# A change to a kernel

A Trainium2 kernel in Tile for eight cores. Each change is traced through the code before it is run; then its result is given, and at the end why.

## The inputs

From the reference program:

~~~python
D_MODEL = 1024
BATCH = 1
SEQ = 256
DEPTH = 2
CTX_LEN = 256
GRID_W = 64
N_MIXERS = 2
FFN_DIM = 2816
N_FOURIER_GROUPS = 4
FOURIER_GROUP_DIM = D_MODEL // N_FOURIER_GROUPS
RET_HEADS = 4
RET_QK_DIM = D_MODEL // RET_HEADS
RET_V_DIM = 2 * D_MODEL // RET_HEADS
RET_QK_TOTAL = RET_HEADS * RET_QK_DIM
RET_V_TOTAL = RET_HEADS * RET_V_DIM
RET_IN_DIM = 2 * RET_QK_TOTAL + 2 * RET_V_TOTAL
RET_CHUNK = 128
ROPE_BASE = 10000.0
N_MOD = 9
NORM_EPS = 1e-6
N_FOURIER_LAYERS = (DEPTH + N_MIXERS - 1) // N_MIXERS
N_RET_LAYERS = DEPTH // N_MIXERS
kernel_name = "hybrid_fourier_retention_prefix_dit"
_drawn_inputs = setup_float32
def setup_float32(seed: int = 0) -> dict:
    key = jax.random.key(0)
    ks = jax.random.split(key, 16)
    f32 = jnp.float32
    base_rate = -np.log(1.0 - 2.0 ** (-5.0 - np.arange(RET_HEADS, dtype=np.float32)))
    base_rate = jnp.asarray(base_rate, dtype=f32)
    return {
        "x": jax.random.normal(ks[0], (BATCH, SEQ, D_MODEL), f32),
        "c": jax.random.normal(ks[1], (BATCH, D_MODEL), f32),
        "ctx": jax.random.normal(ks[2], (BATCH, CTX_LEN, D_MODEL), f32),
        "c_ctx": jax.random.normal(ks[3], (D_MODEL,), f32),
        "ada_w": jax.random.normal(ks[4], (DEPTH, D_MODEL, N_MOD * D_MODEL), f32) * (0.5 * D_MODEL ** -0.5),
        "ada_b": jax.random.normal(ks[5], (DEPTH, N_MOD * D_MODEL), f32) * 0.01,
        "norm_g": 1.0 + 0.02 * jax.random.normal(ks[6], (DEPTH, 3, D_MODEL), f32),
        "final_g": 1.0 + 0.02 * jax.random.normal(ks[7], (D_MODEL,), f32),
        "ffn_w_gate": jax.random.normal(ks[8], (DEPTH, 2, D_MODEL, FFN_DIM), f32) * D_MODEL ** -0.5,
        "ffn_w_up": jax.random.normal(ks[9], (DEPTH, 2, D_MODEL, FFN_DIM), f32) * D_MODEL ** -0.5,
        "ffn_w_down": jax.random.normal(ks[10], (DEPTH, 2, FFN_DIM, D_MODEL), f32) * FFN_DIM ** -0.5,
        "four_w": jax.random.normal(ks[11], (N_FOURIER_LAYERS, D_MODEL, D_MODEL), f32) * D_MODEL ** -0.5,
        "four_b": jax.random.normal(ks[12], (N_FOURIER_LAYERS, D_MODEL), f32) * 0.01,
        "ret_w_in": jax.random.normal(ks[13], (N_RET_LAYERS, D_MODEL, RET_IN_DIM), f32) * D_MODEL ** -0.5,
        "ret_w_out": jax.random.normal(ks[14], (N_RET_LAYERS, RET_V_TOTAL, D_MODEL), f32) * RET_V_TOTAL ** -0.5,
        "ret_decay": base_rate * (1.0 + 0.05 * jax.random.normal(ks[15], (N_RET_LAYERS, 2, RET_HEADS), f32)),
    }
def setup_float32(seed=0):
    import zlib
    import numpy as np
    out = dict(_drawn_inputs(seed))
    spreads = {}
    factors = {'ada_b': 3.777, 'norm_g': 5.184, 'final_g': 7.761, 'four_b': 40.283}
    for name, (base, spread) in spreads.items():
        noise = np.random.default_rng([zlib.crc32(name.encode()), seed]).standard_normal(out[name].shape)
        drawn = base * np.exp(spread * noise) if base else spread * noise
        out[name] = __import__('jax').numpy.asarray(drawn.astype(out[name].dtype))
    for name, factor in factors.items():
        out[name] = (out[name] * factor).astype(out[name].dtype)
    return out
def setup_inputs():
    return {k: jnp.asarray(v).astype(jnp.bfloat16) for k, v in setup_float32(0).items()}
~~~

## The kernel

This version passes the check below. Parts that the changes do not touch are left out, as marked.

~~~python
import math
import numpy as np
import ml_dtypes
import concourse.bass as bass
from concourse import mybir
BF = mybir.dt.bfloat16
F32 = mybir.dt.float32
U16 = mybir.dt.uint16
I32 = mybir.dt.int32
ALU = mybir.AluOpType
ACT = mybir.ActivationFunctionType
AX = mybir.AxisListType
ALLC = ("core_a", "core_b", "hbm")
GROUPS = [list(range(8))]
EPS = 1e-6
RS_WINDOW = 5.0
AG_WINDOW = 1.6
def input_shard_spec():
    return {
        "c": (None, ALLC),
        "c_ctx": (ALLC,),
        "ada_w": (None, ALLC, None),
# ... lines 23 to 46 left out
    def __init__(self, s, t0, n, tag, name):
        self.s, self.t0, self.n, self.tag, self.name = s, t0, n, tag, name
        self.nh = n // 128
        self.pay = n + 2 + 2 * self.nh
def kernel(tc, ins, outs):
    with tc.manual_schedule(
        engines={
            mybir.EngineType.PE,
            mybir.EngineType.DVE,
            mybir.EngineType.Activation,
            mybir.EngineType.SP,
        }
    ):
        emit(tc, ins, outs)
def emit(tc, ins, outs):
# ... lines 62 to 65 left out
    L = Str(0, 0, 256, "0", "lat")
    C = Str(1, 0, 256, "1", "ctx")
    H = [Str(0, 128, 128, "h0", "lat"), Str(0, 0, 128, "h1", "ctx")]
# ... lines 69 to 74 left out
    ):
        NCST = 128 + 2 * 512 + 512
        cst = wp.tile([128, NCST], BF, name="cst")
        rows0 = wp.tile([24, 128], BF, name="rows0")
        rows = wp.tile([32, 128], BF, name="rows")
        cpt = wp.tile([128, 2], BF, name="cpt")
        xn = [wp.tile([128, 2, 1024], BF, name=f"xn{s}", tag=f"xw{s}") for s in range(2)]
        xin = [wp.tile([128, 2, 128], BF, name=f"xin{s}") for s in range(2)]
        wg = [[wp.tile([128, 8, 352], BF, name=f"wg{l}{j}", tag="wg", bufs=2) for j in range(2)] for l in range(2)]
        wu = [[wp.tile([128, 8, 352], BF, name=f"wu{l}{j}", tag="wu", bufs=2) for j in range(2)] for l in range(2)]
        wd = [[wp.tile([128, 3, 1024], BF, name=f"wd{l}{j}", tag="wd", bufs=2) for j in range(2)] for l in range(2)]
        wf = wp.tile([128, 8, 128], BF, name="wf")
        scr = wp.tile([128, 2, 512], F32, tag="xw0", name="scr0")
        scr2 = wp.tile([128, 2, 512], F32, tag="xw1", name="scr2")
        wvo = wp.tile([128, 8, 256], BF, tag="xw0", name="wvo")
        wo = wp.tile([128, 2, 1024], BF, tag="xw1", name="wo")
        dec = wp.tile([128, 2], BF, name="dec")
        ADA = {"0": (0, 0, 2), "A": (0, 2, 5), "B": (0, 5, 9), "C": (1, 0, 6), "D": (1, 6, 8), "E": (1, 8, 9)}
        adk0 = wp.tile([128, 2 * 1024], BF, name="adk0")
        adkA = wp.tile([128, 3 * 1024], BF, tag="wr", name="adkA")
        adkB = wp.tile([128, 4 * 1024], BF, tag="adk", name="adkB")
        adkC = wp.tile([128, 6 * 1024], BF, tag="wr", name="adkC")
        adkD = wp.tile([128, 3 * 1024], BF, tag="adk", name="adkD")
        wr = wp.tile([128, 8, 4, 256], BF, tag="wr", name="wr")
# ... lines 99 to 106 left out
        def load(out_ap, in_ap, dep=None):
            i = nc.sync.dma_start(out=out_ap, in_=in_ap)
            if dep is not None:
                tc.add_manual_dep(i.ins, dep.ins.name, sync_dep, reason="load window")
            return i
        Q = []
        def put(us, out_ap, in_ap):
            Q.append((us, out_ap, in_ap))
        def pump(dep, budget):
            while Q and Q[0][0] <= budget:
                us, o_, i_ = Q.pop(0)
                load(o_, i_, dep)
                dep = None
                budget -= us
        def put_ada(g):
            l, m0, m1 = ADA[g]
            for m in range(m0, m1):
                put(0.78, adk[g][:, (m - m0) * 1024 : (m - m0 + 1) * 1024], ins["ada_w"][l][:, m * 1024 : m * 1024 + 1024])
        def put_gu(l, j, which):
            w, name = ((wg, "ffn_w_gate"), (wu, "ffn_w_up"))[which]
            src = ins[name][l, j].rearrange("(k p) f -> p k f", p=128)
            for h in range(2):
                put(1.07, w[l][j][:, 4 * h : 4 * h + 4, :], src[:, 4 * h : 4 * h + 4, :])
        def put_down(l, j):
            src = ins["ffn_w_down"][l, j]
            for k in range(2):
                put(0.78, wd[l][j][:, k, :], src[128 * k : 128 * k + 128, :])
            put(0.59, wd[l][j][0:96, 2, :], src[256:352, :])
        def put_x(s):
            src = ins[("x", "ctx")[s]][0].rearrange("(t p) d -> p t d", p=128)
            for h in range(2):
                put(0.78, xn[s][:, h, :], src[:, h, :])
        blank = wp.tile([128, 256], BF, name="blank")
        nc.vector.memset(blank[:], 0.0)
        rows_zero = wp.tile([128, 1], BF, name="rows_zero")
# ... lines 142 to 145 left out
        dummy = wp.tile([128, 1], BF, name="dummy")
# ... lines 147 to 157 left out
        ones = wp.tile([128, 1], BF, name="ones")
        nc.vector.memset(ones[:], 1.0)
        zero = wp.tile([128, 1], BF, name="zero")
        nc.vector.memset(zero[:], 0.0)
        dif = wp.tile([128, 2, 256], BF, name="dif")
# ... lines 163 to 166 left out
        def warm(n, pool=pm, tag="m"):
            ps = pool.tile([128, 256], F32, tag=tag, name="ps_warm")
            for _ in range(n):
                nc.tensor.matmul(ps[:], blank[:, 0:128], blank[:], skip_group_check=True)
        st = {}
        rowT = wp.tile([128, 32], F32, name="rowT")
        xT = [wp.tile([128, 256], F32, name=f"xT{s}") for s in range(2)]
        mod = wp.tile([128, 2, 9, 2], F32, name="mod")
        gsc = wp.tile([128, 2, 3, 2], F32, name="gsc")
        shb = wp.tile([128, 2, 3, 2], BF, name="shb")
        def finish_mod(l, m):
            j, kind = divmod(m, 3)
            if kind == 0:
                nc.vector.tensor_copy(shb[:, l, j, :], mod[:, l, m, :])
            elif kind == 1:
                g = rowT[:, 18 + 3 * l + j : 19 + 3 * l + j]
                nc.vector.tensor_scalar(gsc[:, l, j, :], mod[:, l, m, :], 1.0, g, ALU.add, ALU.mult)
            elif j != 1:
                nc.vector.tensor_scalar(mod[:, l, m, :], mod[:, l, m, :], 0.5, None, ALU.mult)
        def ada_matmuls(g, ps=None, ms=None):
            l, m0, m1 = ADA[g]
            n = m1 - m0
            if ps is None:
                pool, tag = (pgu, "g") if g == "C" else (pm, "m")
                ps = pool.tile([128, 8, n, 2], F32, tag=tag, name="ps_adk")
            for m in ms or range(n):
                for r in range(8):
                    c0 = m * 1024 + r * 128
                    nc.tensor.matmul(ps[:, r, m, :], adk[g][:, c0 : c0 + 128], cps[:])
            return ps
        def ada_copy(g, ps):
            l, m0, m1 = ADA[g]
            n = m1 - m0
            raw = ap_.tile([128, 8, n * 4], U16, tag="adas", name="adas", bufs=1)
            i = nc.vector.tensor_copy(raw[:].bitcast(F32), ps[:].rearrange("p r m s -> p r (m s)"))
            return raw, i
        def exchange(raw, rec, stream, **pattern):
            with tc.collective(replica_groups=GROUPS, shared_outs=[rec], sems=1, stream=stream) as cc:
                (recv,) = cc.sems
                inc = cc.remote_dma_broadcast_einops(rec, raw, remote_sem=recv, **pattern)
                cc.wait_inc(recv, inc, acquire=[rec])
        GATHER = dict(repeat="R p f -> S p R f")
        A2A = dict(rearrange="R p S f -> S p R f")
        def ada_partial(g, ps=None):
            raw, i = ada_copy(g, ada_matmuls(g) if ps is None else ps)
            rec = ap_.tile(list(raw.shape), U16, tag="adar", name="adar", bufs=1)
            exchange(raw[:], rec[:], "ada", **A2A)
            return rec
        def ada_steps(g, rec):
            l, m0, m1 = ADA[g]
            n = m1 - m0
            tot = ap_.tile([128, n, 2], F32, tag="adat", name="adat", bufs=1)
# ... lines 219 to 229 left out
        def ada_finish(g, rec):
            for f in ada_steps(g, rec):
                f()
        def ev_tile(S):
            return ap_.tile([128, 8, S.pay], U16, bufs=2 if S.n == 256 else 1, tag=f"every{S.tag}", name="every")
        def broadcast(S, raw):
            e = ev_tile(S)
            exchange(raw[:], e[:], S.name, **GATHER)
            return e[:].bitcast(BF)
        def all_to_all(S, send, dep, w=RS_WINDOW):
            rec = ap_.tile([128, 8, S.n], BF, bufs=1, tag=f"rec{S.tag[-1]}", name="rec")
            exchange(send[:], rec[:], S.name, **A2A)
            pump(dep, w)
            return rec
        class Gather:
            def __init__(self, S, l, j, both=False, split=False, dve=False):
                self.S, self.split = S, split
                s, x = S.s, xT[S.s][:, S.t0 : S.t0 + S.n]
                self.raw = ap_.tile([128, S.pay], U16, tag=f"pay{S.tag}", name="pay")
                pay = self.raw[:].bitcast(BF)
                self.sq = ap_.tile([128, S.n], BF, tag=f"sq{S.tag}", name="sq")
                nc.vector.tensor_copy(pay[:, S.n : S.n + 2], shb[:, l, j, 0:2] if both else shb[:, l, j, s : s + 1].to_broadcast([128, 2]))
                if not dve:
                    nc.scalar.activation(out=self.sq[:], in_=x, func=ACT.Square)
                self.dep = nc.vector.tensor_scalar(pay[:, 0 : S.n], x, gsc[:, l, j, s : s + 1], None, ALU.mult)
                if dve:
                    nc.vector.tensor_tensor(self.sq[:], x, x, ALU.mult)
                if split:
                    self.ev = ap_.tile(
                        [128, 8, S.n + 2], U16, bufs=2 if S.n == 256 else 1, tag=f"every{S.tag}", name="every"
                    )
                    exchange(self.raw[:, 0 : S.n + 2], self.ev[:], S.name, **GATHER)
            def send(self, w):
                S = self.S
                ps = pm.tile([128, S.nh], F32, tag="m", name="ps_ssq")
                for h in range(S.nh):
                    nc.tensor.matmul(ps[:, h : h + 1], self.sq[:, 128 * h : 128 * h + 128], ones[:])
                if self.split:
                    ssq = ap_.tile([128, 2 * S.nh], U16, tag=f"ssq{S.tag}", name="ssq")
                    dep = nc.vector.tensor_scalar(ssq[:].bitcast(F32), ps[:], 128.0 * EPS, None, ALU.add)
                    rec = ap_.tile([128, 8, 2 * S.nh], U16, tag=f"ssr{S.tag}", name="ssr")
                    exchange(ssq[:], rec[:], "ssq" + S.name, **GATHER)
                    st["ssq", S.tag] = rec
                    pump(dep, w)
                    return self.ev[:].bitcast(BF)
                dep = nc.vector.tensor_scalar(
                    self.raw[:, S.n + 2 :].bitcast(F32), ps[:], 128.0 * EPS, None, ALU.add
                )
                e = broadcast(S, self.raw)
                pump(dep, w)
                return e
        def rsqrt_steps(outs_, x, n, tag):
            w = ap_.tile([128, 3, n], F32, tag=f"rs{tag}", name="rs")
            y, t, p = w[:, 0, :], w[:, 1, :], w[:, 2, :]
            def a():
                nc.vector.tensor_scalar(y.bitcast(I32), x.bitcast(I32), -0.5, 1597463007.0, ALU.mult, ALU.add)
            def b():
                if n <= 2:
                    for h in range(n):
                        c = slice(h, h + 1)
                        nc.vector.scalar_tensor_tensor(t[:, c], y[:, c], x[:, c], y[:, c], ALU.mult, ALU.mult)
                else:
                    nc.vector.tensor_tensor(t, y, y, ALU.mult)
                    nc.vector.tensor_tensor(t, t, x, ALU.mult)
            def c():
                nc.vector.scalar_tensor_tensor(p, t, -10.0 / 3.0, t, ALU.add, ALU.mult)
            def d():
                for o_ in outs_:
                    nc.vector.scalar_tensor_tensor(o_, p, 5.0, y, ALU.add, ALU.mult)
            return a, b, c, d
        def rsqrt(outs_, x, n, tag):
            for f in rsqrt_steps(outs_, x, n, tag):
                f()
        def ssq_total(S, ev):
            q = ap_.tile([128, S.nh], F32, tag=f"q{S.tag}", name="q")
            rec = st.pop(("ssq", S.tag), None)
            src = ev[:, :, S.n + 2 :] if rec is None else rec[:]
            src = src.bitcast(F32).rearrange("p r h -> p h r")
            nc.vector.tensor_reduce(q[:], src, AX.X, ALU.add)
            return q
        def inv_rms(S, q, f32=False, bf=True):
            r = ap_.tile([128, S.nh], F32, tag=f"r{S.tag}", name="r") if f32 else None
            rb = ap_.tile([128, S.nh], BF, tag=f"rb{S.tag}", name="rb") if bf else None
            rsqrt([t[:] for t in (rb, r) if t is not None], q[:], S.nh, S.tag)
            return r, rb
        def rms_rows(S, rb, pool=pm, tag="m"):
            rr = ap_.tile([128, S.n + 1], F32, tag=f"rr{S.tag}", bufs=1, name="rr")
            nc.vector.memset(rr[:, S.n : S.n + 1], 1.0)
            ps = pool.tile([128, S.n], F32, tag=tag, name="ps_r")
            for h in range(S.nh):
                nc.tensor.matmul(
                    ps[:, 128 * h : 128 * h + 128], rb[:, h : h + 1].to_broadcast([128, 128]), ident
                )
            nc.scalar.copy(rr[:, 0 : S.n], ps[:])
            return rr
        FT = ((0, 128), (128, 128), (256, 96))
        def proj(ps, w, ev, n, ks=range(8)):
            for k in ks:
                nc.tensor.matmul(ps, w(k), ev[:, k, 0:n], start=k == 0, stop=k == 7)
        def run(hooks, *key):
            if hooks and key in hooks:
                hooks[key]()
        def ffn_in(S, l, j, ev, hooks=None, rb=None, gates_first=False):
            n = S.n
            a = ap_.tile([128, 3, n], BF, tag=f"a{S.tag}", bufs=1, name="a")
            rr = None
            early = rb is not None
            if rb is None:
                rb = inv_rms(S, ssq_total(S, ev))[1]
            pgs, pus = {}, {}
            def gate(i, ks=range(8)):
                f0, fn = FT[i]
                if i not in pgs:
                    pool, tag = (pdn, "d") if i == 2 and gates_first else (pgu, "g")
                    pgs[i] = pool.tile([128, n + 1], F32, tag=tag, name="pg")
                proj(pgs[i][0:fn, :], lambda k: wg[l][j][:, k, f0 : f0 + fn], ev, n + 1, ks)
            def up(i):
                f0, fn = FT[i]
                pus[i] = pgu.tile([128, n + 1], F32, tag="u", name="pu")
                proj(pus[i][0:fn, :], lambda k: wu[l][j][:, k, f0 : f0 + fn], ev, n + 1)
            sgs, tus = {}, {}
            def product(i):
                fn = FT[i][1]
                nc.vector.scalar_tensor_tensor(
                    a[0:fn, i, :], tus[i][0:fn, 0:n], tus[i][0:fn, n : n + 1], sgs[i][0:fn, :], ALU.add, ALU.mult
                )
            def silu(i):
                fn = FT[i][1]
                tg = ap_.tile([128, n + 1], F32, tag=f"tg{n}", name="tg")
                sgs[i] = ap_.tile([128, n], BF, tag=f"sg{n}", name="sg", bufs=3)
                nc.vector.tensor_tensor(tg[0:fn, :], pgs[i][0:fn, :], rr[0:fn, :], ALU.mult)
                nc.scalar.activation(
                    out=sgs[i][0:fn, :], in_=tg[0:fn, 0:n], func=ACT.Silu, bias=tg[0:fn, n : n + 1]
                )
            if gates_first:
                for ks in (range(4), range(4, 8)):
                    for i in range(3):
                        gate(i, ks)
            for i, (f0, fn) in enumerate(FT):
                if i not in pgs:
                    gate(i)
                run(hooks, "p", i)
                if i == 0 and (n == 256 or early):
                    rr = rms_rows(S, rb)
                run(hooks, "g", i)
                up(i)
                if i == 0 and not (n == 256 or early):
                    rr = rms_rows(S, rb)
                run(hooks, "m", i)
                if i not in sgs:
                    silu(i)
                if i == 0 and gates_first:
                    silu(1)
                run(hooks, "s", i)
                if n < 256 and i == 1:
                    product(0)
                tu = ap_.tile([128, n + 1], F32, tag=f"tu{n}", name="tu")
                nc.vector.tensor_tensor(tu[0:fn, :], pus[i][0:fn, :], rr[0:fn, :], ALU.mult)
                run(hooks, "t", i)
                tus[i] = tu
                if n == 256:
                    product(i)
                elif i == 1:
                    product(1)
                run(hooks, "a", i)
                if i == 0 and gates_first:
                    silu(2)
            if n < 256:
                product(2)
            run(hooks, "end")
            return a
        def ffn_out(S, l, j, a, hooks=None, late=False, fast=False):
            n = S.n
            send = ap_.tile([128, 8, n], BF, tag=f"send{S.tag[-1]}", name="send", bufs=1)
            cp = [pdn.tile([128, 2, n], F32, tag="d", name="pd") for q in range(2)]
            cp += [pgu.tile([128, 2, n], F32, tag=t, name="pd") for t in "gu"]
            last = pgu.tile([128, n], F32, tag="g", name="pd") if fast else cp[3][:, 1, :]
            def mm(q, e, i, order=None):
                d = 2 * q + e
                f0, fn = FT[i]
                nc.tensor.matmul(
                    last[:] if q == 3 and e else cp[q][:, e, :],
                    wd[l][j][0:fn, i, 128 * d : 128 * d + 128],
                    a[0:fn, i, :],
                    start=order == 0,
                    stop=order == 1,
                    skip_group_check=True,
                )
            for q in range(3 if n == 256 else 4):
                for e in range(2):
                    mm(q, e, 0, 0 if e == 0 else None)
                    mm(q, e, 1)
                if q == 1:
                    run(hooks, "o", 0)
            for q in range(3):
                for e in range(2):
                    mm(q, e, 2, 1 if e else None)
                if q == 0:
                    run(hooks, "o", 4)
                if (q == 1) != late:
                    nc.vector.tensor_copy(send[:, 2 * q : 2 * q + 2, :], cp[q][:])
                else:
                    nc.scalar.copy(send[:, 2 * q : 2 * q + 2, :], cp[q][:])
                if q == 1:
                    run(hooks, "o", 1)
            run(hooks, "o", 2)
            for e in range(2):
                for i in range(3 if n == 256 else 0):
                    if fast:
                        mm(3, e, i, 0 if i == 0 else 1 if i == 2 else None)
                    else:
                        mm(3, e, i, 0 if e + i == 0 else 1 if e + i == 3 else None)
            if n < 256:
                for e in range(2):
                    mm(3, e, 2, 1 if e else None)
            if fast:
                nc.scalar.copy(send[:, 6, :], cp[3][:, 0, :])
                dep = nc.vector.tensor_copy(send[:, 7, :], last[:])
            else:
                dep = nc.scalar.copy(send[:, 6:8, :], cp[3][:])
            run(hooks, "o", 3)
            return send, dep
        def rs(S, l, j, a, hooks=None, w=RS_WINDOW, fast=False):
            st["rec", S.tag] = all_to_all(S, *ffn_out(S, l, j, a, hooks, fast=fast), w)
        def add_terms(S, l, j):
            t, s = S.tag, S.s
            x = xT[s][:]
            gate = mod[:, l, 6 * j + 2, s : s + 1]
            def a1():
                rec = st["rec", t]
                st["s1", t] = ap_.tile([128, 4, 256], BF, tag=f"s1{t}", name="s1", bufs=1)
                return nc.vector.tensor_tensor(st["s1", t][:], rec[:, 0:4, :], rec[:, 4:8, :], ALU.add)
            def a2():
                st["s2", t] = ap_.tile([128, 2, 256], BF, tag=f"s2{t}", name="s2", bufs=1)
                nc.vector.tensor_tensor(st["s2", t][:], st["s1", t][:, 0:2, :], st["s1", t][:, 2:4, :], ALU.add)
            def a3():
                s2 = st["s2", t]
                nc.vector.tensor_tensor(s2[:, 0, :], s2[:, 0, :], s2[:, 1, :], ALU.add)
            def a4():
                nc.vector.scalar_tensor_tensor(x, st["s2", t][:, 0, :], gate, x, ALU.mult, ALU.add)
            return a1, a2, a3, a4
        def gather(S, l, j, both=False, split=False, dve=False):
            def f():
                st["g", S.tag] = Gather(S, l, j, both, split, dve)
            return f
        def send(S, w=AG_WINDOW):
            def f():
                ev[S.tag] = st["g", S.tag].send(w)
            return f
        def seq(*fs):
            def f():
                for g in fs:
                    g()
            return f
        lg = wp.tile([128, 4], F32, name="lg")
        nlgb = wp.tile([128, 1], F32, name="nlgb")
        masks = wp.tile([128, 4, 256], BF, name="masks")
        mb, me0, me1, me2 = scr[:, 0, :], scr[:, 1, :], scr2[:, 0, :], scr2[:, 1, :]
        ln16 = wp.tile([128, 1], F32, name="ln16")
        nc.vector.memset(ln16[:], -math.log(16.0))
        masks_l = masks[:, 0:2, :].rearrange("p h t -> p (h t)")
        masks_c = masks[:, 2:4, :].rearrange("p h t -> p (h t)")
        def masks_pre0():
            nc.vector.tensor_scalar(lg[:, 2:4], dec[:], -1.0, None, ALU.mult)
            nc.vector.tensor_tensor(lg[:, 0:2], lg[:, 2:4], dec[:], ALU.min)
            nc.vector.tensor_scalar(nlgb[:], lg[:, 1:2], -1.0, None, ALU.mult)
            nc.vector.tensor_scalar(lg[:, 2:4], lg[:, 0:2], 256.0, -math.log(16.0), ALU.mult, ALU.add)
        def masks_pre1():
            nc.vector.tensor_scalar(mb, difT, 0.0, lg[:, 1:2], ALU.min, ALU.mult)
            nc.vector.tensor_scalar(me0, difT, 0.0, lg[:, 0:1], ALU.max, ALU.mult)
        def masks_pre2():
            nc.vector.tensor_tensor(me0, me0, mb, ALU.subtract)
        def masks_exp0():
            nc.scalar.activation(out=masks_l, in_=me0, func=ACT.Exp, bias=ln16[:])
        def masks_exp():
            nc.scalar.activation(out=me1, in_=difT, func=ACT.Exp, scale=lg[:, 0:1], bias=lg[:, 2:3])
            nc.scalar.activation(out=me2, in_=difT, func=ACT.Exp, scale=nlgb[:], bias=lg[:, 3:4])
        def masks_post0():
            for h in range(2):
                blk = masks[:, h, 128 * h : 128 * h + 128]
                nc.vector.scalar_tensor_tensor(blk, ident, 1.0 / 16.0, blk, ALU.mult, ALU.add)
        def masks_post1():
            nc.vector.tensor_tensor(masks_c, me1, me2, ALU.add)
        cps = wp.tile([128, 2], BF, name="cps")
        nc.scalar.activation(out=cps[:], in_=cpt[:], func=ACT.Silu)
# ... lines 515 to 517 left out
        rec0 = ap_.tile([128, 8, 8, 8], U16, tag="adar0", name="adar0", bufs=1)
# ... lines 519 to 547 left out
        def put_wr(t, c0):
            for h in range(2):
                put(0.78, t[:, 4 * h : 4 * h + 4, :], wri[:, 4 * h : 4 * h + 4, bass.ds(c0, 256)])
# ... lines 551 to 561 left out
        def natural(S):
            s = S.s
            pst = [(pm if s else pdn).tile([128, 4, 256], BF, tag="m" if s else "d", name="ps_x") for _ in range(2)]
# ... lines 565 to 569 left out
            q = ap_.tile([128, 2], F32, tag=f"q{S.tag}", name="q")
            for h in range(2):
                junk = ap_.tile([128, 1024], BF, tag="junk", name="junk", bufs=1)
                nc.scalar.activation(out=junk[:], in_=xn[s][:, h, :], func=ACT.Square, accum_out=q[:, h : h + 1])
            return pst, q
        def natural_r(S, q):
            rb = ap_.tile([128, S.nh], BF, tag=f"rb{S.tag}", name="rb")
            eps = lambda: nc.vector.tensor_scalar(q[:], q[:], 1024.0 * EPS, None, ALU.add)
            return rb, [eps, *rsqrt_steps([rb[:]], q[:], S.nh, S.tag)]
        def first_ev(S, pst, steps):
            e = ev_tile(S)
            eb = e[:].bitcast(BF)
            for k in range(8):
                src, g = pst[k % 2][:, k // 2, :], gf[:, k, S.s : S.s + 1]
                if k % 2:
                    nc.scalar.activation(out=eb[:, k, 0:256], in_=src, func=ACT.Copy, scale=g)
                else:
                    nc.vector.tensor_scalar(eb[:, k, 0:256], src, g, None, ALU.mult)
                if k == 0:
                    nc.vector.tensor_copy(eb[:, :, 256:257], sh0[:, :, S.s : S.s + 1])
                if k % 2 == 0 and steps and S.s:
                    steps.pop(0)()
            while steps:
                steps.pop(0)()
            return eb
        ps = pm.tile([128, 24], BF, tag="m", name="ps_rows")
        nc.tensor.transpose(ps[:], rows0[:], cst[0:24, 0:24])
        rowT0 = wp.tile([128, 24], F32, name="rowT0")
# ... lines 598 to 602 left out
        tot0 = wp.tile([128, 8, 2, 2], F32, name="tot0")
# ... lines 604 to 611 left out
        gf = wp.tile([128, 8, 2], F32, name="gf")
# ... lines 613 to 618 left out
        def own_rows():
            ps = pdn.tile([128, 32], BF, tag="d", name="ps_rows")
            nc.tensor.transpose(ps[:], rows[:], cst[0:32, 0:32])
            nc.vector.tensor_copy(rowT[:], ps[:])
            nc.vector.tensor_copy(fg[:], rowT[:, 24:25])
            nc.vector.tensor_scalar(rowT[:, 18:24], rowT[:, 18:24], 12.0, None, ALU.mult)
        def own_x(s):
            ps = pdn.tile([128, 2, 128], BF, tag="d", name="ps_x")
            for h in range(2):
                nc.tensor.transpose(ps[:, h, :], xin[s][:, h, :], ident)
            nc.scalar.copy(xT[s][:], ps[:].rearrange("p h t -> p (h t)"))
        wcs = [wp.tile([128, 4, 2, 128], BF, name=f"wcs{t}") for t in range(2)]
        def fold_four():
            for t in range(2):
                for v, tab, pool, tag in ((0, ctab, pm, "m"), (1, stab, pgu, "gu"[t])):
                    ps = pool.tile([128, 4, 128], F32, tag=tag, name="ps_w")
                    for b in range(2):
                        nc.tensor.matmul(
                            ps[:], tab[:, b, 128 * t : 128 * t + 128], wf[:, b::2, :], start=b == 0, stop=b == 1
                        )
                    if v == 0:
                        nc.scalar.copy(wcs[t][:, :, 0, :], ps[:])
                    else:
                        nc.scalar.mul(wcs[t][:, :, 1, :], ps[:], -1.0)
        def ctx_natural():
            st["pst"], st["qc"] = natural(C)
        def ctx_ev():
            st["rbc"], steps = natural_r(C, st["qc"])
            ev["1"] = first_ev(C, st["pst"], steps)
        def ada_part(g, ps=None):
            def f():
                st["ada", g] = ada_partial(g, ps)
            return f
        def four_r(S):
            e = ev[S.tag]
            q = ssq_total(S, e)
            st["zr", S.tag], _ = inv_rms(S, q, f32=True, bf=False)
            sh16 = ap_.tile([128, 8, 1], BF, tag=f"sh16{S.tag}", name="sh16")
            i = nc.vector.tensor_scalar(sh16[:], e[:, :, 256:257], 16.0, None, ALU.mult)
            st["sh16", S.tag] = sh16
            return i
        fgb = wp.tile([128, 128], F32, name="fgb")
        gd = wp.tile([128, 128], BF, name="gd")
        xhl = ap_.tile([128, 2, 256], BF, tag="xhl", name="xhl", bufs=1)
        fg = wp.tile([128, 1], BF, name="fg")
        def final_gain():
            ps = pm.tile([128, 128], F32, tag="m", name="ps_fg")
            nc.tensor.matmul(ps[:], fg[:].to_broadcast([128, 128]), ident)
            nc.scalar.mul(fgb[:], ps[:], 12.0)
        def final_gate():
            nc.vector.tensor_scalar(gd[:], ident, mod[:, 1, 8, 0:1], None, ALU.mult)
        def four_bias(S):
            s = S.s
            bg = ap_.tile([128, 1], F32, tag=f"bg{s}", name="bg")
            nc.vector.tensor_tensor(bg[:], mod[:, 0, 5, s : s + 1], rowT[:, 25:26], ALU.mult)
            nc.vector.tensor_scalar(xT[s][:], xT[s][:], bg[:], None, ALU.add)
        def spread(Y, l, j, l2, j2, extra=None, both=False, w=AG_WINDOW):
# ... lines 676 to 684 left out
            for k, (before, fs) in (extra or {}).items():
                h[k] = seq(*fs, h[k]) if before and k in h else seq(h[k], *fs) if k in h else seq(*fs)
            return h
        def finish(g):
            return lambda: ada_finish(g, st["ada", g])
        a = ffn_in(
# ... lines 691 to 697 left out
            rb=rb,
            gates_first=True,
        )
        rs(
# ... lines 702 to 730 left out
        def four_z(S, mid=None):
            s, e = S.s, ev[S.tag]
            z = ap_.tile([128, 2, 256], BF, tag=f"z{s}", bufs=1, name="z")
            r = st["zr", S.tag]
            ps = [pdn.tile([128, 256], F32, tag="d", name="pz") for _ in range(2)]
            for h, ks in ((0, (0, 2, 4, 6)), (1, (0, 2, 4, 6)), (0, (1, 3, 5, 7)), (1, (1, 3, 5, 7))):
                for k in ks:
# ... lines 738 to 743 left out
                    )
                if h and ks[0] == 0 and mid is not None:
                    mid()
            for h in range(2):
                nc.scalar.activation(out=z[:, h, :], in_=ps[h][:], func=ACT.Copy, scale=r[:, h : h + 1])
            return z
        def four_y(S, z):
            s, sh16 = S.s, st["sh16", S.tag]
            py = pm.tile([128, 256], F32, tag="m", name="py")
            for h in range(2):
                nc.tensor.matmul(py[:], z[:, h, 0:128], ctab[:, h, :], start=h == 0, stop=False)
                nc.tensor.matmul(py[:], z[:, h, 128:256], stab[:, h, :], start=False, stop=False)
                if h == 0:
                    for k in range(8):
                        nc.tensor.matmul(py[:, 0:1], wcs[k % 2][:, k // 2, 0, :], sh16[:, k, :], start=False, stop=False)
            nc.tensor.matmul(py[:, 0:1], wcs[0][:, 0, 0, :], zero[:], start=False, stop=True)
            return py
        def four_add(S, py):
            s = S.s
            nc.vector.scalar_tensor_tensor(xT[s][:], py[:], mod[:, 0, 5, s : s + 1], xT[s][:], ALU.mult, ALU.add)
# ... lines 764 to 768 left out
        py = four_y(L, zl)
# ... lines 770 to 773 left out
        four_add(L, py)
        send(C, 0.0)()
        gather(L, 0, 2, split=True)()
        masks_exp0()
        psa = ada_matmuls("C", ms=range(6))
        masks_exp()
        send(L, 0.0)()
        pump(four_r(C), 5.6)
        zc = four_z(C)
        final_gain()
        four_bias(C)
        rb = inv_rms(L, ssq_total(L, ev["0"]))[1]
        ada_part("C", psa)()
        nc.scalar.activation(out=dummy[:], in_=rows_zero[:], func=ACT.Silu)
        a = ffn_in(
            L,
            0,
            1,
            ev["0"],
            {("p", 0): seq(lambda: four_add(C, four_y(C, zc)), gather(C, 0, 2)), ("s", 1): send(C, 2.7), ("a", 0): masks_post1, ("a", 1): masks_post0},
            rb=rb,
        )
        def ctx_rms():
            st["rbc"] = inv_rms(C, ssq_total(C, ev["1"]))[1]
        rs(L, 0, 1, a, {("o", 0): ctx_rms, ("o", 1): finish("C")})
        a = ffn_in(
            C, 0, 1, ev["1"], spread(L, 0, 1, 1, 0), rb=st["rbc"]
        )
        rs(C, 0, 1, a)
        wv = wr[:, :, 2, :]
        wsum = wp.tile([128, 8, 2], F32, name="wsum")
        wmean = wp.tile([128, 8], F32, name="wmean")
        def sum_v(k0, k1):
            def f():
                for n in range(k0, k1):
                    k, i = divmod(n, 2)
                    junk = ap_.tile([128, 1024], BF, tag="junk", name="junk", bufs=1)
                    nc.scalar.activation(
                        out=junk[:, 0:256], in_=(wv, wvo)[i][:, k, :], func=ACT.Copy, accum_out=wsum[:, k, i : i + 1]
                    )
            return f
        def mean_v():
            nc.vector.tensor_tensor(wmean[:], wsum[:, :, 0], wsum[:, :, 1], ALU.add)
            nc.vector.tensor_scalar(wmean[:], wmean[:], -1.0 / 512.0, None, ALU.mult)
        def centre_v(k0, k1):
            for k in range(k0, k1):
                if k % 2:
                    nc.scalar.activation(
                        out=wv[:, k, :], in_=wv[:, k, :], func=ACT.Identity, bias=wmean[:, k : k + 1]
                    )
                else:
                    nc.vector.tensor_scalar(wv[:, k, :], wv[:, k, :], wmean[:, k : k + 1], None, ALU.add)
        a = ffn_in(
            L,
            1,
            0,
            ev["0"],
            spread(C, 0, 1, 1, 0, {("a", 2): (False, [sum_v(0, 4)])}),
        )
        rs(L, 1, 0, a)
        sum_v(4, 6)()
        a = ffn_in(
            C,
            1,
            0,
            ev["1"],
            spread(L, 1, 0, 1, 1, {("s", 0): (False, [sum_v(6, 11)]), ("s", 1): (False, [sum_v(11, 12)]), ("a", 2): (False, [sum_v(12, 16)])}, both=True),
        )
        rs(C, 1, 0, a, w=2.7)
        def v_col():
            e = ev["0"]
            ps = pm.tile([128, 2, 2], F32, tag="m", name="ps_vb")
            for h in range(2):
                for k in range(8):
                    nc.tensor.matmul(
                        ps[:, h, :], wv[:, k, 128 * h : 128 * h + 128], e[:, k, 256:258], start=k == 0, stop=k == 7
                    )
            col = ap_.tile([128, 2, 2], BF, tag="vbcol", name="vbcol")
            nc.scalar.copy(col[:], ps[:])
            return col
        def v_bias(col):
            both = pm.tile([128, 2, 256], F32, tag="m", name="ps_vbb")
            for s in range(2):
                for h in range(2):
                    nc.tensor.matmul(
                        both[:, s, 128 * h : 128 * h + 128], col[:, h, s : s + 1].to_broadcast([128, 128]), ident
                    )
            vb = ap_.tile([128, 2, 256], F32, tag="vb", bufs=1, name="vb")
            nc.scalar.copy(vb[:], both[:])
            return vb
        def v_matmuls(S, pool, tags, mid=None):
            e, both = ev[S.tag], []
            for h in range(2):
                if h and mid is not None:
                    mid()
                ps = pool.tile([128, 256], F32, tag=tags[h], name="ps_v")
                for k in range(8):
                    nc.tensor.matmul(
                        ps[:], e[:, k, 128 * h : 128 * h + 128], wv[:, k, :], start=k == 0, stop=k == 7
                    )
                both.append(ps)
            return both
        def v_evac(v, both, r, vb, hs=(0, 1)):
            for h in hs:
                dep = nc.vector.scalar_tensor_tensor(
                    v[:, h, :], both[h][:], r[:, h : h + 1], vb, ALU.mult, ALU.add
                )
            return dep
        def head_proj(S, which, mid=None, tags="gu"):
            both = []
            for half in range(2):
                if half and mid is not None:
                    mid()
                ps = pgu.tile([128, 257], F32, tag=tags[half], name="ps_h")
                proj(ps[:], lambda k: wr[:, k, which, 128 * half : 128 * half + 128], ev[S.tag], 257)
                both.append(ps)
            return both
        def scaled(ps, rr, nm):
            t = ap_.tile([128, 257], F32, tag=nm, name="t" + nm)
            nc.vector.tensor_tensor(t[:], ps[:], rr[:], ALU.mult)
            return t
        def biased(ps, rr, nm, mid=None):
            both = ap_.tile([128, 2, 256], BF, tag=nm, bufs=1, name=nm)
            for i, p in enumerate(ps):
                t = scaled(p, rr, ("tg256", "tu256")[i])
                nc.scalar.activation(out=both[:, i, :], in_=t[:, 0:256], func=ACT.Identity, bias=t[:, 256:257])
                if i == 0 and mid is not None:
                    mid()
            return both
        def rotate(b, nm, mids=()):
            mids = list(mids)
            def mid():
                if mids:
                    mids.pop(0)()
            o_ = ap_.tile([128, 2, 256], BF, tag=nm, bufs=1, name=nm)
            c, s_ = [ap_.tile([128, 2, 256], BF, tag=f"rot{i}", name=f"rot{i}", bufs=1) for i in range(2)]
            for t, tab in ((c, cosT), (s_, sinT)):
                nc.vector.tensor_tensor(t[:], b[:], tab.unsqueeze(1).to_broadcast([128, 2, 256]), ALU.mult)
            mid()
            nc.vector.tensor_tensor(o_[:, 0, :], c[:, 0, :], s_[:, 1, :], ALU.subtract)
            mid()
            nc.vector.tensor_tensor(o_[:, 1, :], c[:, 1, :], s_[:, 0, :], ALU.add)
            for f in mids:
                f()
            return o_
        q = ssq_total(L, ev["0"])
        mean_v()
        r, rb = inv_rms(L, q, f32=True)
        centre_v(0, 8)
        pq = head_proj(L, 0)
        rr = rrl = rms_rows(L, rb)
        c1, c2, c3, c4 = add_terms(C, 1, 0)
        bq = biased(pq, rr, "bq", c1)
        c2()
        c3()
        c4()
        gather(C, 1, 1, split=True)()
        pk = head_proj(L, 1)
        gl = [ap_.tile([128, 2, 128], BF, tag=f"gl{t}", bufs=1, name="gl") for t in range(2)]
        pgl = {}
        def gate_part(t, d):
            if d == 0:
                pgl[t] = (pgu, pdn)[t].tile([128, 2, 129], F32, tag="gd"[t], name="ps_g")
            c0, n = ((128, 129), (0, 128))[t]
            for k in range(8):
                nc.tensor.matmul(
                    pgl[t][:, d, 0:n],
                    wr[:, k, 3, 128 * d : 128 * d + 128],
                    ev["0"][:, k, c0 : c0 + n],
                    start=d + k == 0,
                    stop=d + k == 8,
                    skip_group_check=True,
                )
        tgl = ap_.tile([128, 2, 129], F32, tag="tgl", bufs=1, name="tgl")
        tgl1 = ap_.tile([128, 2, 128], F32, tag="tgl1", bufs=1, name="tgl1")
        def gate_evac(t):
            c0, n = ((128, 129), (0, 128))[t]
            tt = (tgl, tgl1)[t]
            nc.vector.tensor_tensor(
                tt[:], pgl[t][:, :, 0:n], rrl[:, c0 : c0 + n].unsqueeze(1).to_broadcast([128, 2, n]), ALU.mult
            )
            for d in range(2):
                nc.scalar.activation(out=gl[t][:, d, :], in_=tt[:, d, 0:128], func=ACT.Silu, bias=tgl[:, d, 128:129])
        gate_part(0, 0)
        gate_part(0, 1)
        vrow = v_col()
        bk = biased(pk, rr, "bk")
        send(C, 0.0)()
        psd = ada_matmuls("D", pgu.tile([128, 8, 2, 2], F32, tag="u", name="ps_adk"))
        ql = rotate(bq, "ql")
        rawd, _ = ada_copy("D", psd)
        recd = ap_.tile(list(rawd.shape), U16, tag="adar", name="adar", bufs=1)
        exchange(rawd[:], recd[:], "ada", **A2A)
        rc = ap_.tile([128, 2], F32, tag="r1", name="r")
        rbc = ap_.tile([128, 2], BF, tag="rb1", name="rb")
        def rc_sum():
            q = ssq_total(C, ev["1"])
            rc_steps.extend(rsqrt_steps([rbc[:], rc[:]], q[:], 2, "1"))
        rc_steps = []
        kl = rotate(bk, "kl", [rc_sum, lambda: rc_steps[0](), lambda: [f() for f in rc_steps[1:]]])
        pv = v_matmuls(L, pdn, ("d", "d"))
        vb = v_bias(vrow)
        vl = ap_.tile([128, 2, 256], BF, tag="v0", bufs=1, name="v")
        def half_tiles(nm):
            return [ap_.tile([128, 2, 128], BF, tag=f"{nm}{t}", bufs=1, name=nm) for t in range(2)]
        sT = [half_tiles(f"st{s}") for s in range(2)]
        py = {}
        def scores(kk, s, t):
            t0 = H[t].t0
            ps = pm.tile([128, 2, 128], F32, tag="m", name="ps_s")
            for h in range(2):
                for d in range(2):
                    nc.tensor.matmul(
                        ps[:, h, :],
                        kk[:, d, 128 * h : 128 * h + 128],
                        ql[:, d, t0 : t0 + 128],
                        start=d + h == 0,
                        stop=d + h == 2,
                        skip_group_check=True,
                    )
            return lambda: nc.vector.tensor_tensor(
                sT[s][t][:], ps[:], masks[:, 2 * s : 2 * s + 2, t0 : t0 + 128], ALU.mult
            )
        def y_part(v, s, t):
            if s == 0:
                py[t] = pdn.tile([128, 2, 128], F32, tag="d", name="ps_y")
            for d in range(2):
                for h in range(2):
                    nc.tensor.matmul(
                        py[t][:, d, :],
                        v[:, h, 128 * d : 128 * d + 128],
                        sT[s][t][:, h, :],
                        start=s + d + h == 0,
                        stop=s + d + h == 3,
                        skip_group_check=True,
                    )
        zz, ysq = half_tiles("zz"), half_tiles("ysq")
        def y_evac(t):
            nc.vector.tensor_tensor(zz[t][:], py[t][:], gl[t][:], ALU.mult)
            nc.scalar.activation(out=ysq[t][:], in_=py[t][:], func=ACT.Square)
        mask = []
        rrc = []
        def latent_scores():
            mask.append(scores(kl, 0, 0))
            rrc.append(rms_rows(C, rbc))
            mask.pop()()
        pk = head_proj(C, 1, latent_scores, "ug")
        def values0():
            v_evac(vl, pv, r, vb[:, 0, :], (0,))
# ... lines 1023 to 1028 left out
        vc = ap_.tile([128, 2, 256], BF, tag="v1", bufs=1, name="v")
# ... lines 1030 to 1041 left out
        def out_proj(t):
            T = H[t]
            sendr = ap_.tile([128, 8, 128], BF, tag=f"send{T.tag[-1]}", name="sendr", bufs=1)
            ps = [pgu.tile([128, 2, 128], F32, tag="gu"[c % 2], name="ps_o") for c in range(4)]
            psv[t] = pm.tile([128, 1], F32, tag="m", name="ps_vs")
            for d in range(2):
                for c, p in enumerate(ps):
# ... lines 1049 to 1054 left out
                    )
                    if d == 0 and c == 3:
                        for e in range(2):
                            nc.tensor.matmul(psv[t][:], ysq[t][:, e, :], ones[:], start=e == 0, stop=e == 1)
            for c, p in enumerate(ps):
# ... lines 1060 to 1062 left out
                if c % 2:
                    dep = nc.vector.tensor_copy(o_, p[:])
                else:
                    dep = nc.scalar.copy(o_, p[:])
            return sendr, dep
        def stats_send(t):
            vraw = ap_.tile([128, 2], U16, tag="vraw", name="vraw")
            nc.vector.tensor_scalar(
                vraw[:].bitcast(F32), psv[t][:], 64.0 / (9.0 * 512.0), 32.0 * EPS / 9.0, ALU.mult, ALU.add
            )
            vrec[t] = ap_.tile([128, 8, 2], U16, tag="vrec", name="vrec")
            exchange(vraw[:], vrec[t][:], "ada", **GATHER)
        diag = {}
        def scales(t, others=()):
            others = list(others)
            vs = ap_.tile([128, 4], F32, tag="vs", name="vs")
            vr = ap_.tile([128, 4], F32, tag="vr", name="vr")
# ... lines 1080 to 1083 left out
            ]:
                f()
                if others:
                    g = others.pop(0)
                    g and g()
            diag[t] = ap_.tile([128, 4, 128], BF, tag=f"diag{t}", name="diag", bufs=1)
            for h in (0, 2, 3, 1):
                if h == 1 or t and h == 3:
                    nc.scalar.activation(out=diag[t][:, h, :], in_=ident, func=ACT.Copy, scale=vr[:, h : h + 1])
                else:
                    nc.vector.tensor_scalar(diag[t][:, h, :], ident, vr[:, h : h + 1], None, ALU.mult)
        s0 = out_proj(0)
# ... lines 1096 to 1098 left out
        pse = ada_matmuls("E", pdn.tile([128, 8, 1, 2], F32, tag="d", name="ps_adk"))
# ... lines 1100 to 1103 left out
        def ret_sum(t, ps, r0, r1):
            rec = st["rec", H[t].tag]
            for r_ in range(r0, r1):
                nc.tensor.matmul(ps[:], rec[:, r_, :], diag[t][:, r_ // 2, :], start=r_ == 0, stop=r_ == 7)
        def ret_add(t, ps):
            x = xT[0][:, H[t].t0 : H[t].t0 + 128]
            nc.vector.scalar_tensor_tensor(x, ps[:], mod[:, 1, 5, 0:1], x, ALU.mult, ALU.add)
            gather(H[t], 1, 2)()
        ps_ro = [pdn.tile([128, 128], F32, tag="d", name="ps_ro") for t in range(2)]
# ... lines 1113 to 1116 left out
        def second_half():
            ret_sum(1, ps_ro[1], 0, 8)
            ret_add(1, ps_ro[1])
        def split_x():
            return (
                lambda: nc.vector.tensor_copy(xhl[:, 0, :], xT[0][:]),
                lambda: nc.vector.tensor_tensor(xhl[:, 1, :], xT[0][:], xhl[:, 0, :], ALU.subtract),
            )
        def final_send(T):
            rec = st["rec", T.tag]
            ps = pgu.tile([128, 128], F32, tag="g", name="ps_f")
# ... lines 1128 to 1131 left out
            raw = ap_.tile([128, 130], U16, tag=f"payf{T.tag}", name="payf")
            junk = ap_.tile([128, 128], F32, tag="junkf", name="junkf")
            nc.scalar.activation(out=junk[:], in_=ps[:], func=ACT.Square, accum_out=raw[:, 128:130].bitcast(F32))
            nc.vector.tensor_tensor(raw[:, 0:128].bitcast(BF), ps[:], fgb[:], ALU.mult)
            e = ap_.tile([128, 8, 130], U16, tag=f"evf{T.tag}", name="evf")
            exchange(raw[:], e[:], T.name, **GATHER)
            return e
        def final_out(T, e):
            q = ap_.tile([128, 1], F32, tag=f"q{T.tag}", name="q")
            nc.vector.tensor_reduce(q[:], e[:, :, 128:130].bitcast(F32).rearrange("p r h -> p h r"), AX.X, ALU.add)
            rms = ap_.tile([128, 1], F32, tag=f"rms{T.tag}", name="rms")
            nc.scalar.activation(out=rms[:], in_=q[:], func=ACT.Sqrt, scale=9.0 / 64.0, bias=eps_f[:])
            r = ap_.tile([128, 1], F32, tag=f"r{T.tag}", name="r")
            nc.vector.reciprocal(r[:], rms[:])
            res = ap_.tile([128, 8, 128], BF, tag=f"s1{T.tag[-1]}", name="res", bufs=1)
# ... lines 1147 to 1158 left out
        dummy32 = wp.tile([128, 1], F32, name="dummy32")
        eps_f = wp.tile([128, 1], F32, name="eps_f")
        nc.vector.memset(eps_f[:], 1024.0 * EPS * 9.0 / 64.0)
        def prep_h1():
            q = ssq_total(H[1], ev["h1"])
            rb = ap_.tile([128, 1], BF, tag="rbh1", name="rb")
            st["rbh"] = rb
            s_a, s_b, s_c, s_d = rsqrt_steps([rb[:]], q[:], 1, "h1")
            x_a, x_b = split_x()
            seq(x_a, s_a, final_gate, s_b, s_c, s_d, x_b)()
# ... lines 1169 to 1187 left out
~~~

## The check

Each version is built for the chip and then run in the instruction-level simulator with its race detector on. The run must end, and the outputs must be finite and agree with the reference within bounds. A version can fail by a data race, a semaphore race, a deadlock, NaN or inf, wrong values, a read of memory that it has not written, or a refusal by the build. The simulator fills memory that was never written with NaN and refuses most reads of bytes that still belong to an earlier tile. Tile gives a tile its slot at its first write; tiles of one tag take their slots in the order in which the code first writes them, while other ready work may be reordered; a deadlock over slots is found when the kernel is built.

## Change 1, to the kernel above

~~~diff
--- before.py
+++ after.py
@@ -355,7 +355,7 @@
                 )
             def silu(i):
                 fn = FT[i][1]
-                tg = ap_.tile([128, n + 1], F32, tag=f"tg{n}", name="tg")
+                tg = ap_.tile([128, n + 1], F32, tag=f"tg{n}", name="tg", bufs=3)
                 sgs[i] = ap_.tile([128, n], BF, tag=f"sg{n}", name="sg", bufs=3)
                 nc.vector.tensor_tensor(tg[0:fn, :], pgs[i][0:fn, :], rr[0:fn, :], ALU.mult)
                 nc.scalar.activation(
@@ -380,6 +380,7 @@
                     silu(i)
                 if i == 0 and gates_first:
                     silu(1)
+                    silu(2)
                 run(hooks, "s", i)
                 if n < 256 and i == 1:
                     product(0)
@@ -392,8 +393,6 @@
                 elif i == 1:
                     product(1)
                 run(hooks, "a", i)
-                if i == 0 and gates_first:
-                    silu(2)
             if n < 256:
                 product(2)
             run(hooks, "end")
~~~

### Trace

1. The diff, hunk by hunk.
 - Hunk 1: `tg` in `silu` gets `bufs=3`. It touches SBUF tags `tg256` and, where the width is 128, `tg128` in `ap_`. Shape stays `[128, n + 1]` F32.
 - Hunk 2: with `gates_first`, `silu(2)` follows `silu(1)` at i = 0, ahead of hook ("s", 0). It touches `pgs[2]` (a `pdn` bank, tag "d"), `rr`, one `tg` slot and one `sg` slot.
 - Hunk 3: the old `silu(2)` after hook ("a", 0) is removed.

2. Slots of `tg` in the `gates_first` call. It is the first `ffn_in`, with `rb=rb`. Its leading arguments are left out, but the wide stream has n = 256. At i = 0, `silu(0)` takes slot 0, `silu(1)` slot 1 and `silu(2)` slot 2. Each tile is written by `nc.vector.tensor_tensor(tg[0:fn, :], ...)` and read only by the Silu activation that follows. With three slots, the third multiply waits for no release. Even with two slots it would wait only for Silu 0, which needs nothing later on VectorE. No cycle arises at either count.

3. Slots of `sg`: the tag already has `bufs=3`. Before, sg0 and sg1 were written, `product(0)` ran, and then sg2 was written. Now all three are live before `product(0)`. Does the third need a slot still held? Slots 0, 1 and 2 hold exactly the three tiles, and this is the first `ffn_in`. At i = 1 and i = 2, `if i not in sgs: silu(i)` skips, so no fourth tile appears. The next call's first `sg` waits for `product(0)` of this one, which comes earlier in program order. `bufs=3` closes this.

4. Is `pgs[2]` complete at the new place? The loop `for ks in (range(4), range(4, 8))` issues `gate(i, ks)` for i = 0, 1, 2 before the main loop. `proj` starts at k = 0 and stops at k = 7, so all eight matmuls of tile 2 precede `up(0)` on TensorE. `pgs[2]` uses `pdn` tag "d"; `pgs[0]` and `pgs[1]` use `pgu` tag "g". Tile supplies the wait from the matmul to the VectorE read. Rows 0:96 are written, multiplied and activated, so rows 96:128 are never read.

5. Is `rr` written by then? `early` is true, so `rr = rms_rows(S, rb)` runs at i = 0 before `up(0)`. It sets column n by memset and columns 0:n by the ScalarE copy. `silu(0)` already needs the whole of it. The bias `tg[0:96, 256:257]` is written by the same multiply. This closes.

6. Does the move invert an order with a hook? The hooks of this call are left out. Those at "s", "t" and "a" of i = 0 formerly preceded `silu(2)` and now follow it. The inputs of `silu(2)` are `pgs[2]` and `rr`, both issued before those hooks, so it needs nothing from them. In the other direction, a hook that takes a `pdn` "d" tile can only find the bank of `pgs[2]` released sooner. The old order held it longer. No deadlock is introduced, and first writes of tag "d" keep their order.

7. PSUM conflict: the new VectorE read of `pgs[2]` falls nearer to the matmuls of `up(0)`. That tile is in `pgu` tag "u", and two live tiles never share a bank. The multiply has one PSUM operand (`pgs`) and one SBUF operand (`rr`), which respects the Trainium skill's PSUM rule of at most one PSUM tensor input for VectorE. Both start at partition 0, so no quadrant mismatch arises.

8. Other users of the tag: `scaled(p, rr, ("tg256", "tu256")[i])` allocates `tg256` without `bufs`, so requests for that tag now differ from `silu`'s 3. Shape and dtype are equal, `[128, 257]` F32. `biased` takes one such tile per call and reads it at once with Identity. Either count serves it: the q tile and the k tile each wait at most for an earlier reader. The Trainium skill does not say whether a differing count is refused; no printed line shows a refusal, so this remains a residual risk.

9. Space: one more slot of 1028 bytes padded, and about half of that for `tg128`, if the default is two. The growth is small; the `ap_` total cannot be formed.

10. Values: `product(i)` still reads `sgs[i]` and `tus[i]` for the same i, with unchanged arithmetic. Calls without `gates_first` still run `silu(i)` once per i.

11. Weighing: no fault follows from the printed lines. The riskiest new access is the early read of `pgs[2]`, closed by the `for ks` loop that finishes all gates first. The unequal `bufs` on `tg256` is the only open doubt, a possible build refusal. The forecast is a pass.

Verdict before the run: it passes the check (chance of passing: 87 in 100).

### Result

The version was refused by the build.

~~~text
AssertionError: In a pool, same tags must have the same bufs, align_bytes and offset, but bufs 2 != 3 or align_bytes 32 != 32 or offset None != None for tg256
~~~

## Trying a fix

Step 8 named this fault. The message sets `bufs 2 != 3` for `tg256`: 3 is the count in `silu`, 2 the default left in `scaled`. A repair must give `tg256` count 3 in `scaled` while `tu256`, unset everywhere in print, keeps 2.

~~~diff
--- before.py
+++ after.py
@@ -889,5 +889,5 @@
             return both
         def scaled(ps, rr, nm):
-            t = ap_.tile([128, 257], F32, tag=nm, name="t" + nm)
+            t = ap_.tile([128, 257], F32, tag=nm, name="t" + nm, bufs=3 if nm == "tg256" else 2)
             nc.vector.tensor_tensor(t[:], ps[:], rr[:], ALU.mult)
             return t
~~~

Both printed requests for `tg256` now ask for 3 slots, and `tu256` still asks for 2 in both places, so the equality test should hold. `tg128` is requested only by `silu` in print. Two risks remain: a left-out line that requests one of these tags directly, and the SBUF total, which grows by about 1.6 KiB per partition and was not yet tested. The moved `silu(2)` reads only finished inputs, so a pass is likely. Chance of passing: 84 in 100.

The patched version passed the check.

The run confirms that one count for `tg256` lets the build through. Nothing was run on a chip, and the move of `silu(2)` and the third `tg` slots were run only together, so neither is proven alone. The patch cures the fault for the check and keeps the whole change, at the price of one more SBUF slot for each of `tg256` and `tg128`. The word "must" before the patch is too strong: giving `tg` in `silu` a tag of its own would also satisfy the rule, though that was not run.

## Why change 1 failed

Within one pool, every tile of one tag must have the same `bufs`, `align_bytes` and `offset`; the assertion in the build's message states this rule. An omitted `bufs` counts as the pool's default, so the rule applies to it as well. Before the change both `silu` and `scaled` omitted the count, and the two requests agreed.

On a chip. The build refuses this version, so no program exists and nothing reaches a chip.

The trace in hindsight. Step 8 went wrong. It found the exact pair, writing that "requests for that tag now differ from `silu`'s 3", and then argued that "Either count serves it". That weighs slot demand, not whether one tag may be declared with two counts. Step 11 named the build refusal as "the only open doubt" and still forecast a pass.

The printed code pointed the other way without stating the rule. Tags that set a count and are used from several places repeat it, as `every` does with `bufs=2 if S.n == 256 else 1` in both `ev_tile` and `Gather`, and `s1` with `bufs=1` in both `a1` and `final_out`.

Step 9's "1028 bytes padded" is loose: 257 × 4 = 1028 bytes is the unpadded row. The reordering of `silu(2)` in steps 2 to 7 met no objection: the patched version keeps it, with three `tg256` slots.

To carry over. When a change sets `bufs` on a tag, find every other `tile` call in that pool that can produce the same tag string, including tags passed as arguments such as `nm`, and check that each asks for the same count, an omitted `bufs` counting as the pool's default. The same holds for a change to `align_bytes` or `offset`.
